# A change to a kernel

A Trainium2 kernel in raw Bass. Each change is traced through the code before it is run; then its result is given, and at the end why.

## The inputs

From the reference program:

~~~python
D_MODEL = 2048
BATCH = 1
SEQ = 256
DEPTH = 1
DEC_BATCH = 8
DEC_SEQ = 1
PAST_LEN = 2048
PAGE_SIZE = 128
S5_WIDTH = D_MODEL // 2
S5_GROUP = 16
S5_GROUPS = S5_WIDTH // S5_GROUP
S5_STATE = 64
HG_WIDTH = D_MODEL // 2
HG_HEAD_DIM = 128
HG_HEADS = HG_WIDTH // HG_HEAD_DIM
HG_CHUNK = 64
SPLIT_SIZES = (S5_WIDTH, HG_WIDTH, HG_WIDTH, HG_WIDTH, HG_WIDTH, D_MODEL, D_MODEL)
IN_COLS = sum(SPLIT_SIZES)
SPLIT_POINTS = tuple(np.cumsum(SPLIT_SIZES)[:-1].tolist())
N_GROUPS = 4
EXPERTS_PER_GROUP = 8
N_EXPERTS = N_GROUPS * EXPERTS_PER_GROUP
TOP_K = 2
D_EXPERT = 256
PLE_DIM = 256
DEEPNORM_ALPHA = (2 * DEPTH) ** 0.25
DEEPNORM_BETA = (8 * DEPTH) ** -0.25
LN_EPS = 1e-5
RMS_EPS = 1e-6
DT_MIN = 1e-3
DT_MAX = 1e-1
kernel_name = "s5_hgrn2_gated_parallel_hiermoe_decoder_step"
F32 = jnp.float32
~~~

The reference program's inputs, by name, type and shape:

~~~text
x_prompt: float32 [1, 256, 2048]
x_sample: float32 [8, 1, 2048]
p_prompt: float32 [1, 1, 256, 256]
p_sample: float32 [1, 8, 1, 256]
state_s5_re: float32 [1, 8, 64, 64]
state_s5_im: float32 [1, 8, 64, 64]
state_hgrn: float32 [1, 8, 8, 128, 128]
w_in: float32 [1, 2048, 9216]
s5_lambda_re: float32 [1, 64, 64]
s5_lambda_im: float32 [1, 64, 64]
s5_log_dt: float32 [1, 64]
s5_b_re: float32 [1, 64, 64, 16]
s5_b_im: float32 [1, 64, 64, 16]
s5_c_re: float32 [1, 64, 16, 64]
s5_c_im: float32 [1, 64, 16, 64]
s5_d: float32 [1, 1024]
s5_w_glu: float32 [1, 1024, 1024]
hg_lower_bounds: float32 [1, 1024]
hg_norm_gain: float32 [1, 128]
w_branch_a: float32 [1, 1024, 2048]
w_branch_b: float32 [1, 1024, 2048]
w_out: float32 [1, 2048, 2048]
ln1_gain: float32 [1, 2048]
ln1_bias: float32 [1, 2048]
w_group_router: float32 [1, 2048, 4]
b_group_router: float32 [1, 4]
w_expert_router: float32 [1, 2048, 32]
b_expert_router: float32 [1, 32]
w_exp_gate: float32 [1, 32, 2048, 256]
w_exp_up: float32 [1, 32, 2048, 256]
w_exp_down: float32 [1, 32, 256, 2048]
w_ple_proj: float32 [1, 256, 2048]
w_ple_gate: float32 [1, 2048, 2048]
ln2_gain: float32 [1, 2048]
ln2_bias: float32 [1, 2048]
~~~

## The kernel

This version passes the check below. Parts that the changes do not touch are left out, as marked.

~~~python
from contextlib import ExitStack
import numpy as np
import concourse.bass as bass
from concourse import mybir
F32 = mybir.dt.float32
F32R = mybir.dt.float32r
I32 = mybir.dt.int32
U32 = mybir.dt.uint32
ALU = mybir.AluOpType
ACT = mybir.ActivationFunctionType
AX_X = mybir.AxisListType.X
P = 128
D = 2048
KD = D // P
T = 256
NB = 8
NT = T + NB
# ... lines 18 to 24 left out
NEXP = GROUPS * EPG
RM = 10
FIXED = 4
# ... lines 28 to 40 stand in the diff
C_MASK = C_RS + 512
C_END = C_MASK + 8 * 128
def shape_constants():
# ... lines 44 to 62 left out
BLK_IN, BLK_GLU, BLK_BB, BLK_BA, BLK_O, BLK_END = 0, 18, 20, 24, 28, 32
N_IN, N_GLU, N_BB, N_BA, N_O, N_END = 0, 72, 76, 84, 92, 108
# ... lines 65 to 69 left out
def build(nc, t, outs):
# ... lines 71 to 73 left out
    R_XT = R_CONST + 17920
    R_Z = R_XT + KD * NT * 4
# ... lines 76 to 79 left out
    R_AR = R_HI + RH * 8192
    assert R_AR + 59520 <= end
    used_const = [R_CONST]
    def at(name, off, shape, dt=F32):
        return nc.alloc_sbuf_tensor_at(name, shape, dt, offset=off)
    def const(name, shape, dt=F32):
        size = 4
        for s in shape[1:]:
            size *= s
        off = used_const[0]
        used_const[0] = off + (size + 31) // 32 * 32
        assert used_const[0] <= R_XT, name
        return at(name, off, shape, dt)
    ident = const("ident", [P, 128])
    lowtri = const("lowtri", [P, 128])
    iota = const("iota", [P, 128])
    ones = const("ones", [P, 128])
# ... lines 97 to 117 left out
    rstd = const("rstd", [P, 3])
    nmr = const("nmr", [P, 3])
# ... lines 120 to 181 left out
    YAL = at("YAL", R_AR + 3 * ZSZ, [P, KW, NT], F32R)
    YBH = at("YBH", R_AR + 4 * ZSZ, [P, KW, NT], F32R)
    YBL = at("YBL", R_AR + 5 * ZSZ, [P, KW, NT], F32R)
# ... lines 185 to 191 stand in the diff
    ptok = at("ptok", R_AR + 52416, [P, 3, 256])
    HT = at("HT", R_XT, [P, KD, NT])
    plebuf = at("plebuf", sigtmp_at, [P, 4, NT])
    atok = at("atok", R_Z, [P, 3, D])
    hH = at("hH", R_AR + 24576, [P, 2, KD, 128], F32R)
    hL = at("hL", R_AR, [P, 2, KD, 128], F32R)
    hS = at("hS", R_AR + 52384, [P, KD, 128], F32R)
# ... lines 199 to 204 left out
    Xg = at("Xg", R_Z + 24576, [P, KD, 256])
# ... lines 206 to 212 left out
    logT = at("logT", R_Z + 40960, [36, NT])
# ... lines 214 to 240 left out
    total = at("total", o + 3584, [P, NEXP])
    choice = at("choice", o + 3712, [P, 2, 3, NEXP])
    spot = at("spot", o + 4480, [P, 2, 3, NEXP])
# ... lines 244 to 249 stand in the diff
    rank = const("rank", [P, 3, NEXP])
    flagf = const("flagf", [P, 2])
    flag = const("flag", [P, 1], I32)
    order = const("order", [P, NEXP], I32)
    with ExitStack() as ctx:
        def sem(name):
            return ctx.enter_context(nc.semaphore(name))
        bank = [ctx.enter_context(nc.psum_tensor(f"bank{n}", [P, 512], F32)) for n in range(8)]
# ... lines 258 to 260 left out
        ln_ld, p_ld, r_ld, ln2_ld = sem("ln1_loaded"), sem("p_loaded"), sem("router_loaded"), sem("ln2_loaded")
        landed = [sem(f"chunk_landed{s}") for s in range(RD)]
        m_land = [sem(f"expert_chunk_landed{n}") for n in range(RM)]
        hi_done, lo_done, chunk_used = sem("high_done"), sem("low_done"), sem("chunk_used")
        acc_ready = sem("tile_summed")
        acc_read = [sem(f"bank{m}_read") for m in range(4)]
        sig_ready = sem("sigmoid_ready")
        misc_ready = sem("side_bank_ready")
        misc_read = {b: sem(f"side_bank{b}_read") for b in (4, 5, 6, 7)}
        chain = sem("vector_chain")
        xh_done, xt_done = sem("x_high_done"), sem("x_split_done")
        a_hi, a_lo, a_raw = sem("act_high"), sem("act_low"), sem("act_raw")
        s_ones = sem("ones_set")
# ... lines 274 to 283 left out
        h_kts, h_blk, h_new = sem("hg_k_decayed"), sem("hg_v_spread"), sem("hg_state_new")
        h_stq = [sem("hg_state_in0"), sem("hg_state_in1")]
        h_sto = [sem("hg_state_out0"), sem("hg_state_out1")]
# ... lines 287 to 295 stand in the diff
        oh_ready, sel_ready, flag_ready = sem("groups_chosen"), sem("selection_ready"), sem("flag_ready")
        order_ready = sem("expert_order_ready")
        ple_sum, ple_sig = sem("ple_gate_summed"), sem("ple_sigmoid_done")
# ... lines 299 to 305 stand in the diff
        final_vectors = sem("final_vectors_there")
        f_var, f_sq, f_nmr, f_norm = (sem("final_variance"), sem("final_deviation"), sem("final_scalars"),
# ... lines 308 to 310 left out
        def chunk(n):
            def view(w, kq, cb, nk, nc_):
# ... lines 313 to 335 left out
        misc = {}
# ... lines 337 to 339 left out
        def ple_places(cb, kqs):
            for kq in kqs:
                m_at["pg", cb, kq] = len(m_size)
                m_size.append(16)
            if 3 in kqs:
                m_at["pp", cb] = len(m_size)
                m_size.append(16)
        def down_places(rnd, g):
            for h in range(2):
# ... lines 349 to 355 stand in the diff
                    for i in range(len(experts)):
                        m_at["g", rnd, g, s, i] = len(m_size)
                        m_size.append(32)
                    if rnd == 0 and g in PLE_AT:
                        ple_places(PLE_AT[g], PLE_SLICE.get(s, ()))
# ... lines 361 to 365 left out
        def gate_up_done(eng, rnd, g):
            eng.wait_ge(m_used, m_at["g", rnd, g, 3, len(PLANS[rnd][g]) - 1] + 1)
        def down_done(eng, rnd, g, h):
            eng.wait_ge(m_used, m_at["d", rnd, g, h, len(PLANS[rnd][g]) - 1] + 1)
        def group_before(rnd, g):
            return (rnd, g - 1) if g else (rnd - 1, len(PLANS[rnd - 1]) - 1)
        def by_k(x):
            return x.rearrange("p (k f) -> p k f", k=KD)
        def by_feature(x):
            return x.rearrange("p (k f) -> p f k", k=KD)
        def side_read(eng, name):
            n, b, use = misc[name]
            eng.wait_ge(misc_read[b], use)
        def summed(eng, blk, m):
# ... lines 380 to 382 left out
            for b0, n0, kqs in ((BLK_O, N_O, 4), (BLK_BA, N_BA, 2), (BLK_BB, N_BB, 2),
                                (BLK_GLU, N_GLU, 2), (BLK_IN, N_IN, 4)):
                if blk >= b0:
                    eng.wait_ge(chunk_used, n0 + kqs * (blk - b0 + 1))
# ... lines 387 to 389 left out
        def _(pe):
            ring = [4, 5, 6, 7]
            def side(name):
                b = ring[0]
                ring.append(ring.pop(0))
                uses[b] += 1
                misc[name] = (len(misc), b, uses[b])
                if uses[b] > 1:
                    pe.wait_ge(misc_read[b], uses[b] - 1)
                return bank[b]
            def stored(name):
                side_read(pe, name)
            def mm(out, w, x, start, stop):
                return nc.tensor.matmul(out, w, x, start=start, stop=stop)
# ... lines 404 to 457 left out
            def hgrn(hg, p):
# ... lines 459 to 473 left out
                if p <= 7:
# ... lines 475 to 478 left out
                    for hp in range(2):
# ... lines 480 to 482 left out
                        for q in range(4):
                            hh, c = 2 * hp + q // 2, q % 2
                            cs = slice(c * 128, (c + 1) * 128)
# ... lines 486 to 541 left out
            for c in range(N_GLU):
# ... lines 543 to 590 left out
                if c == S5_END:
# ... lines 592 to 603 left out
                    last.then_inc(misc_ready, 1)
# ... lines 605 to 614 left out
            def dense(n0, n1, blk0, kqs, xh, xl, after=None, parts=(0, 0)):
                for n in range(n0, n1):
                    kq, blk = (n - n0) % kqs, blk0 + (n - n0) // kqs
                    if n - n0 < parts[1]:
                        pe.wait_ge(a_lo, parts[0] + kq)
# ... lines 620 to 632 left out
            for k in range(2):
# ... lines 634 to 636 left out
                last.then_inc(misc_ready, 1)
            def to_tokens(name, src, ready):
                def go(j):
                    pe.wait_ge(ready, j + 1)
                    for tt, (t0, tn) in enumerate(TOK):
                        b = side((name, j, tt))
                        for q in range(4):
                            last = nc.tensor.transpose(b[0:tn, q * 128:(q + 1) * 128],
                                                       src[:, 4 * j + q, t0:t0 + tn], ident[:, :])
# ... lines 646 to 669 stand in the diff
                last.then_inc(misc_ready, 1)
            def fixed_counts():
                b = side("fixed")
                pe.wait_ge(oh_ready, 2)
                for tt, (t0, tn) in enumerate(TOK):
                    cs = slice(tt * FIXED, (tt + 1) * FIXED)
# ... lines 676 to 680 left out
                last.then_inc(misc_ready, 1)
            def counts():
                b = side("rank")
                pe.wait_ge(oh_ready, 3)
                for tt, (t0, tn) in enumerate(TOK):
                    cs = slice(tt * NEXP, (tt + 1) * NEXP)
                    for s in range(tt):
                        mm(b[0:tn, cs], ones[:, 0:tn], mem[:, s], s == 0, False)
                    mm(b[0:tn, cs], lowtri[0:tn, 0:tn], mem[0:tn, tt], tt == 0, True)
                for tt, (t0, tn) in enumerate(TOK):
                    last = mm(b[:, 3 * NEXP:4 * NEXP], ones[0:tn, :], mem[0:tn, tt], tt == 0, tt == 2)
                last.then_inc(misc_ready, 1)
            downs = [0]
            ples = [0]
# ... lines 695 to 700 stand in the diff
                c = m_at["pg", cb, kq]
# ... lines 702 to 711 stand in the diff
                    if kq == 3 and m < 3:
                        last.then_inc(ple_sum, 1)
                last.then_inc(m_used, 1)
            def ple_projection(cb):
                c = m_at["pp", cb]
                m_landed(pe, c)
                for m in range(4):
                    pe.wait_ge(ple_sig, 4 * cb + m + 1)
                    for k in range(2):
                        last = mm(bank[m][:, 0:NT], mslot[c % RM][:, k * 512 + m * 128:k * 512 + (m + 1) * 128],
                                  pT[:, k], k == 0, k == 1)
                    if m < 3:
                        last.then_inc(ple_prod, 1)
                last.then_inc(m_used, 1)
                ples[0] += 1
            def ple_tokens(cb):
                pe.wait_ge(ple_mul, 4 * cb + 4)
                for tt, (t0, tn) in enumerate(TOK):
                    b = side(("ple", cb, tt))
                    for q in range(4):
                        last = nc.tensor.transpose(b[0:tn, q * 128:(q + 1) * 128], plebuf[:, q, t0:t0 + tn],
                                                   ident[:, :])
# ... lines 734 to 745 stand in the diff
                sel = [selm[:, buf, 0, cols].bitcast(F32), selm[:, buf, 1, cols].bitcast(F32),
                       sels[0:NB, buf, cols].bitcast(F32)]
                b = side(("st", rnd, g))
                for tt, (t0, tn) in enumerate(TOK):
                    last = nc.tensor.transpose(b[:, t0:t0 + tn], sel[tt], ident[0:tn, 0:tn])
                last.then_inc(misc_ready, 1)
                b = side(("cg", rnd, g))
                for tt, (t0, tn) in enumerate(TOK):
                    e0 = PLANS[rnd][g][0]
                    last = mm(b[:, 0:ne], sel[tt], comb[0:tn, tt, e0:e0 + ne], tt == 0, tt == 2)
                last.then_inc(misc_ready, 1)
            def gather(rnd, blk, u):
                b, buf = side(("ga", rnd, blk, u)), blk % 2
# ... lines 759 to 767 left out
                last.then_inc(misc_ready, 1)
            def scatter(rnd, g, nb):
# ... lines 770 to 772 left out
                for tt, (t0, tn) in enumerate(TOK):
                    b = side(("sc", rnd, g, nb, tt))
                    mm(b[0:tn, :], SelT[:, g % 2, t0:t0 + tn], outh[:, nb % 2, :], True, False)
                    mm(b[0:tn, :], SelT[:, g % 2, t0:t0 + tn], outl[:, nb % 2, :], False, True).then_inc(misc_ready, 1)
# ... lines 777 to 821 left out
            def turn(rnd, g):
# ... lines 823 to 827 left out
                last.then_inc(misc_ready, 1)
            def expert_round(rnd):
                groups = len(PLANS[rnd])
                if rnd == 0:
                    ring[:] = [5, 6, 7]
                    pe.wait_ge(split_done, 3)
# ... lines 834 to 847 stand in the diff
                            gather(rnd, nxt, 2 * s)
                            gather(rnd, nxt, 2 * s + 1)
                        if s == 2:
                            slots(rnd, g)
                        if rnd == 0 and g in PLE_AT:
                            for kq in PLE_SLICE.get(s, ()):
# ... lines 854 to 869 left out
            more = pe.value_load(flag[0:1, 0:1], min_val=0, max_val=1)
# ... lines 871 to 874 left out
        def _(sp):
# ... lines 876 to 896 left out
            for i in range(2):
                cs = slice(i * D // 2, (i + 1) * D // 2)
# ... lines 899 to 927 left out
            def ple_load(cb, kqs):
                for kq in kqs:
                    c = m_at["pg", cb, kq]
                    slot_free(c)
                    sp.dma_start(mslot[c % RM].rearrange("p (k n) -> p k n", k=4),
                                 t["w_ple_gate"][0].rearrange("(p k) n -> p k n", p=P)[
                                     :, 4 * kq:4 * kq + 4, cb * 512:(cb + 1) * 512]).then_inc(m_land[c % RM], 16)
                if 3 in kqs:
                    c = m_at["pp", cb]
                    slot_free(c)
                    sp.dma_start(mslot[c % RM][:, 0:1024].rearrange("p (k n) -> p k n", k=2),
                                 t["w_ple_proj"][0].rearrange("(k p) n -> p k n", p=P)[
                                     :, :, cb * 512:(cb + 1) * 512]).then_inc(m_land[c % RM], 16)
            def expert_round(rnd):
# ... lines 942 to 963 left out
                for g in range(len(plan)):
# ... lines 965 to 968 left out
                    for s in range(4):
                        gate_up_load(g, s)
                        if rnd == 0 and g in PLE_AT:
                            ple_load(PLE_AT[g], PLE_SLICE.get(s, ()))
                    if g:
                        down_load(g - 1)
                down_load(len(plan) - 1)
# ... lines 976 to 982 stand in the diff
            with sp.If(more > 0):
                for rnd in range(1, len(PLANS)):
                    expert_round(rnd)
            y = outs
            for tt in NORM_ORDER:
                t0, tn = TOK[tt]
                sp.wait_ge(*((f_out, tt + 1) if tt < 2 else (f_small, 1)))
                dst = y[0][0, t0:t0 + tn, :] if tt < 2 else y[1].rearrange("b a d -> (b a) d")
                sp.dma_start(dst, atok[0:tn, tt, :]).then_inc(y_out, 16)
            sp.wait_ge(y_out, 48)
        @block.gpsimd
        def _(pool):
            def state_view(x, h):
                return x[0, :, h].rearrange("b k v -> k b v")
            for k in range(KD):
                side_read(pool, ("x", k))
                nc.gpsimd.tensor_tensor(XL[:, k, :], XT[:, k, :], XH[:, k, :].bitcast(F32),
                                        ALU.subtract).then_inc(xt_done, 1)
# ... lines 1001 to 1023 left out
            for h in range(HEADS):
# ... lines 1025 to 1027 left out
                if h + 2 < HEADS:
                    pool.wait_ge(misc_ready, misc[("o", hg, hh)][0] + 1)
# ... lines 1030 to 1038 left out
            pool.dma_start(ptok[0:NB, 2, :], t["p_sample"][0].rearrange("b a c -> (b a) c")).then_inc(p_ld, 32)
            pool.wait_ge(chunk_used, N_BA)
            pool.dma_start(wrr[:, :, 0:4], t["w_group_router"][0].rearrange("(p k) g -> p k g", p=P)).then_inc(
                r_ld, 16)
            pool.dma_start(wrr[:, :, 4:36], t["w_expert_router"][0].rearrange("(p k) g -> p k g", p=P)).then_inc(
# ... lines 1044 to 1071 stand in the diff
            def side(name):
                n, b, use = misc[name]
                act.wait_ge(misc_ready, n + 1)
                return bank[b], misc_read[b]
            for k in range(KD):
                b, read = side(("x", k))
                nc.scalar.activation(XH[:, k, :], b[:, 0:NT], ACT.Copy).then_inc(xh_done, 1)
            act.wait_ge(s_par, 48)
            nc.scalar.activation(dtn[:, :], dtn[:, :], ACT.Exp).then_inc(dt_exp, 1)
            def high(n):
                s = split_count(n)
                act.wait_ge(landed[n % RD], 16 * (n // RD + 1))
                if s >= RH:
                    prev = n - RH if n - RH >= N_GLU or n < N_GLU else 4 * SPLIT_IN - RH + (n - N_GLU)
                    act.wait_ge(chunk_used, prev + 1)
                nc.scalar.activation(hi[:, s % RH, :], raw[:, n % RD, :], ACT.Copy).then_inc(hi_done, 1)
            def hgrn(hg, p):
                if p == 0:
                    for n, name in enumerate((("v", hg, 0), ("v", hg, 1), ("sv", hg), ("sk", hg))):
                        b, read = side(name)
                        if n < 2:
                            nc.scalar.activation(vtok[:, n].rearrange("p h v -> p (h v)"), b[:, :],
                                                 ACT.Copy).then_inc(read, 1)
                        else:
                            nc.scalar.activation((svtok, sktok)[n - 2][:, :], b[0:NB, :], ACT.Copy).then_inc(
                                read, 1)
                if p == 8:
                    for c in range(2):
                        b, read = side(("k", hg, c))
                        nc.scalar.activation(ktok[:, c].rearrange("p h v -> p (h v)"), b[:, :],
                                             ACT.Copy).then_inc(read, 1)
                if p == 9:
                    b, read = side(("S", hg, 0))
                    nc.scalar.activation(S0[:, :, :].rearrange("p h v -> p (h v)"), b[:, :],
                                         ACT.Copy).then_inc(read, 1)
# ... lines 1107 to 1111 left out
                if p == 14:
                    act.wait_ge(h_ms, hg + 1)
                    nc.scalar.activation(rr[:, 1, :], rr[:, 0, :], ACT.Sqrt).then_inc(h_sqrt, 1)
            high(0)
            for c in range(N_GLU):
# ... lines 1117 to 1129 left out
                if c == 5 or c == 6:
                    for ri in range(2):
                        for half in range(2):
                            b, read = side((c, ri, half))
                            dst = (BBT, CT)[c - 5][:, ri, half * 4:half * 4 + 4, :].rearrange("p k n -> p (k n)")
                            nc.scalar.activation(dst, b[:, :], ACT.Copy,
                                                 scale=-1.0 if c == 6 and ri else 1.0).then_inc(read, 1)
# ... lines 1137 to 1145 left out
                if c % 4 == 3:
                    for m in range(4):
# ... lines 1148 to 1158 left out
                        if z == 5 and j == 0:
                            act.wait_ge(chunk_used, 4 * SPLIT_IN)
                        dst = (U, Q, FG, IV, G)[z][:, j] if z < 5 else (
                            GA[:, J - 5 * KW] if J < 5 * KW + KD else GB[:, J - 5 * KW - KD])
                        nc.scalar.activation(dst, src, ACT.Copy if z in (0, 3) else ACT.Sigmoid).then_inc(
                            acc_read[m], 1)
            def bulk(xh, xraw, ready):
                act.wait_ge(*ready)
                nc.scalar.activation(xh, xraw, ACT.Copy).then_inc(a_hi, 1)
# ... lines 1168 to 1173 left out
            for n in range(N_GLU, N_END):
# ... lines 1175 to 1182 left out
                if n < N_BB and n % 2 == 1:
                    blk, b0 = (n - N_GLU) // 2, BLK_GLU
                    for m in range(4):
                        summed(act, BLK_GLU + blk, m)
                        k = 2 * KW + 4 * blk + m
                        act.wait_ge(acc_read[(m + 2) % 4], b0 + blk + (m >= 2))
                        nc.scalar.activation(sigtmp[:, k % 2, :], bank[m][:, 0:NT], ACT.Sigmoid).then_inc(
                            sig_ready, 1)
                if n == N_O:
                    for k in range(2):
                        b, read = side(f"p{k}")
                        nc.scalar.activation(pT[:, k, :], b[:, 0:NT], ACT.Copy).then_inc(read, 1)
                def to_htok(j):
                    for tt, (t0, tn) in enumerate(TOK):
                        b, read = side(("h", j, tt))
                        act.wait_ge(stat_done, 3 * j + tt + 1)
                        nc.scalar.activation(by_feature(htok[0:tn, tt, :])[:, 32 * j:32 * j + 32, :],
                                             b[0:tn, :].rearrange("p (f k) -> p f k", k=KD),
# ... lines 1201 to 1227 stand in the diff
            nc.scalar.activation(rsm[:, :, 1], rsm[:, :, 0], ACT.Exp).then_inc(r_exp2, 1)
            def ple_sigmoid(cb):
                if cb:
                    act.wait_ge(misc_ready, misc["ple", cb - 1, 2][0] + 1)
                for m in range(4):
                    if m < 3:
                        act.wait_ge(ple_sum, 3 * cb + m + 1)
# ... lines 1235 to 1241 stand in the diff
                b, read = side(("cg", rnd, g))
                ne = len(PLANS[rnd][g])
                width = 128 // ne
                for i in range(ne):
                    rows = slice(width * i, width * (i + 1))
                    last = nc.scalar.activation(combg[rows, g % 2:g % 2 + 1], b[rows, i:i + 1], ACT.Copy)
# ... lines 1248 to 1255 stand in the diff
                        down_done(act, rnd, g, nb // 2)
                    if nb >= 2:
                        act.wait_ge(misc_ready, misc["sc", rnd, g, nb - 2, 2][0] + 1)
                    elif first_group[rnd] + g:
                        act.wait_ge(misc_ready, misc[("sc", *group_before(rnd, g), nb + 2, 2)][0] + 1)
                    else:
                        act.wait_ge(sel_ready, 2)
                    nc.scalar.activation(outh[:, nb % 2, :], bank[nb][:, :], ACT.Copy).then_inc(out_high, 1)
            def silu(rnd, g):
                gate_up_done(act, rnd, g)
                nc.scalar.activation(gsil[:, :], bank[4][:, 0:FE], ACT.Silu).then_inc(silu_done, 1)
            def turn(rnd, g):
                b, read = side(("hid", rnd, g))
                nc.scalar.activation(hidT[:, :, :].rearrange("p j s -> p (j s)"), b[:, 0:256], ACT.Copy).then_inc(
# ... lines 1270 to 1294 left out
            more = act.value_load(flag[0:1, 0:1], min_val=0, max_val=1)
# ... lines 1296 to 1298 left out
            for i, tt in enumerate(NORM_ORDER):
# ... lines 1300 to 1303 left out
                nc.scalar.activation(atok[0:tn, tt, :], atok[0:tn, tt, :], ACT.Identity,
                                     bias=nmr[0:tn, tt:tt + 1], scale=rstd[0:tn, tt:tt + 1]).then_inc(f_norm, 1)
        @block.vector
        def _(dve):
# ... lines 1308 to 1315 left out
            def side(name):
                n, b, use = misc[name]
                dve.wait_ge(misc_ready, n + 1)
                return bank[b], misc_read[b]
# ... lines 1320 to 1495 left out
            def level(hg, i):
# ... lines 1497 to 1502 left out
                def half(x, u):
# ... lines 1504 to 1872 left out
            for n in range(N_GLU, N_END):
# ... lines 1874 to 1887 left out
                if n < N_BB and n % 2 == 1:
                    blk = (n - N_GLU) // 2
                    for m in range(4):
# ... lines 1891 to 1894 left out
                        last.then_inc(acc_read[m], 1)
                    dve.wait_ge(acc_read[3], BLK_GLU + blk + 1)
                    v.memset(told, 0.0).then_inc(a_raw, 1)
                if N_BB <= n < N_BA and n % 2 == 1:
                    for m in range(4):
                        J = 4 * ((n - N_BB) // 2) + m
                        summed(dve, BLK_BB + J // 4, m)
                        v.tensor_tensor(GB[:, J, :], bank[m][:, 0:NT], GB[:, J, :], ALU.mult).then_inc(
                            acc_read[m], 1)
                if N_BA <= n < N_O and n % 2 == 1:
                    blk = (n - N_BA) // 2
                    for m in range(4):
                        J = 4 * blk + m
                        summed(dve, BLK_BA + blk, m)
                        v.tensor_tensor(GA[:, J, :], bank[m][:, 0:NT], GA[:, J, :], ALU.mult).then_inc(
                            acc_read[m], 1)
                    js = slice(4 * blk, 4 * blk + 4)
                    for m in range(4):
                        dve.wait_ge(acc_read[m], BLK_BA + blk + 1)
# ... lines 1914 to 1916 left out
                if N_O <= n and (n - N_O) % 4 == 3:
                    for m in range(4):
                        J = n - N_O - 3 + m
                        summed(dve, BLK_O + J // 4, m)
                        v.scalar_tensor_tensor(out=XT[:, J, :], in0=XT[:, J, :], scalar=ALPHA,
                                               in1=bank[m][:, 0:NT], op0=ALU.mult, op1=ALU.add).then_inc(
                            acc_read[m], 1)
                    for m in range(4):
                        dve.wait_ge(acc_read[m], BLK_O + (n - N_O) // 4 + 1)
                    v.memset(told, 0.0).then_inc(hpre, 1)
                if n == N_END - 1:
# ... lines 1928 to 1932 left out
                    for tt, (t0, tn) in enumerate(TOK):
                        deviations(tt, tn)
                    settle()
                    v.memset(told, 0.0).then_inc(ln_var, 1)
                    dve.wait_ge(ln_sq, 1)
                    link(v.reciprocal(rstd[:, :], rstd[:, :]))
# ... lines 1939 to 1973 stand in the diff
            def ple_product(cb):
                for m in range(4):
                    if m < 3:
                        dve.wait_ge(ple_prod, 3 * cb + m + 1)
                    else:
                        dve.wait_ge(m_used, m_at["pp", cb] + 1)
                    v.tensor_tensor(plebuf[:, m, :], bank[m][:, 0:NT], plebuf[:, m, :], ALU.mult).then_inc(
                        ple_mul, 1)
            def ple_add(cb):
                for tt, (t0, tn) in enumerate(TOK):
                    b, read = side(("ple", cb, tt))
                    cs = slice(cb * 512, (cb + 1) * 512)
# ... lines 1986 to 1994 stand in the diff
                    cs = slice(nb * 512, (nb + 1) * 512)
                    v.tensor_tensor(atok[0:tn, tt, cs], atok[0:tn, tt, cs], b[0:tn, :], ALU.add).then_inc(read, 1)
                if nb == 3:
                    for tt in range(3):
                        side_read(dve, ("sc", rnd, g, nb, tt))
            def store(rnd, g, nb):
# ... lines 2001 to 2015 stand in the diff
                v.scalar_tensor_tensor(out=hid[:, :], in0=bank[4][:, FE:2 * FE], scalar=combg[:, g % 2:g % 2 + 1],
                                       in1=gsil[:, :], op0=ALU.mult, op1=ALU.mult).then_inc(hid_done, 1)
            def expert_round(rnd):
                groups = len(PLANS[rnd])
                if rnd:
                    for tt, (t0, tn) in enumerate(TOK):
                        for cs, taken in ((slice(0, WIDE), 64), (slice(WIDE, NEXP), 64 if rnd > 1 else 32)):
                            link(v.tensor_scalar(rank[0:tn, tt, cs], rank[0:tn, tt, cs], -float(taken), None,
                                                 ALU.add))
                    settle()
                    dve.wait_ge(misc_ready, misc["cg", rnd - 1, len(PLANS[rnd - 1]) - 1][0] + 1)
                    select(rnd, 0)
# ... lines 2028 to 2034 stand in the diff
                    if rnd == 0 and g in PLE_AT:
                        ple_product(PLE_AT[g])
# ... lines 2037 to 2042 stand in the diff
            with dve.If(more > 0):
                for rnd in range(1, len(PLANS)):
                    expert_round(rnd)
                dve.wait_ge(ln2_ld, 32 * len(PLANS))
# ... lines 2047 to 2051 left out
            def final_statistics(i):
# ... lines 2053 to 2059 left out
                v.tensor_scalar(rstd[0:tn, tt:tt + 1], mv[0:tn, tt, 1:2], LN_EPS, None, ALU.add).then_inc(f_var, 1)
            def final_scalars(i):
# ... lines 2062 to 2064 left out
                final_link(v.reciprocal(rstd[0:tn, tt:tt + 1], rstd[0:tn, tt:tt + 1]))
                dve.wait_ge(tail, done[0])
                v.scalar_tensor_tensor(out=nmr[0:tn, tt:tt + 1], in0=mv[0:tn, tt, 0:1], scalar=-1.0,
                                       in1=rstd[0:tn, tt:tt + 1], op0=ALU.mult, op1=ALU.mult).then_inc(f_nmr, 1)
            def final_gain_bias(i):
                tt = NORM_ORDER[i]
                dve.wait_ge(f_norm, i + 1)
                v.tensor_tensor(atok[:, tt, :], atok[:, tt, :], ln2[:, 0, :], ALU.mult).then_inc(gained, 1)
                dve.wait_ge(gained, 2 + i)
                v.tensor_tensor(atok[:, tt, :], atok[:, tt, :], ln2[:, 1, :], ALU.add).then_inc(f_out, 1)
            dve.wait_ge(ln2_ld, 32)
            v.memset(told, 0.0).then_inc(final_vectors, 1)
            final_statistics(0)
            final_scalars(0)
# ... lines 2079 to 2104 left out
~~~

## The check

Each version is built for the chip and then run in the instruction-level simulator with its race detector on. The run must end, and the outputs must be finite and agree with the reference within bounds. A version can fail by a data race, a semaphore race, a deadlock, NaN or inf, wrong values, a read of memory that it has not written, or a refusal by the build. The simulator fills memory that was never written with NaN and refuses most reads of bytes that still belong to an earlier tile.

## Change 1, to the kernel above

~~~diff
--- before.py
+++ after.py
@@ -28,13 +28,17 @@
 WIDE = 8
 PAIRS = [[2 * g, 2 * g + 1] for g in range(NEXP // 2)]
 QUADS = [[WIDE + 4 * g + i for i in range(4)] for g in range((NEXP - WIDE) // 4)]
-PLANS = [PAIRS[:WIDE // 2] + QUADS] + [PAIRS] * 4
-PLE_AT = {5: 1, 6: 2, 7: 3}
+PLANS = [PAIRS[:2] + QUADS[:2] + PAIRS[2:4] + QUADS[2:]] + [PAIRS] * 4
+PLE_AT = {2: 0, 3: 1, 6: 2, 7: 3}
+REST_AT = 8
 PLE_SLICE = {1: (0,), 2: (1,), 3: (2, 3)}
 ALPHA = 2.0 ** 0.25
 LN_EPS, RMS_EPS = 1e-5, 1e-6
 TOK = [(0, 128), (128, 128), (256, 8)]
 NORM_ORDER = (2, 0, 1)
+NORM_ACT = ((0, 0), (0, 1), (2, 1))
+NORM_DVE = ((2, 0), (1, 0), (1, 1))
+HT_ACT = (9, 11, 13, 15)
 LEVELS = [1, 2, 4, 8, 16, 32, 64]
 C_ID, C_LT, C_IO, C_MJ, C_MC, C_MB, C_CS = 0, 128, 256, 384, 388, 390, 392
 C_RS = 408
@@ -185,7 +189,6 @@
     MH = at("MH", R_Z + ZSZ, [P, KD, NT], F32R)
     ML = at("ML", R_Z + 3 * ZSZ, [P, KD, NT], F32R)
     htok = at("htok", R_AR, [P, 3, D])
-    ln1 = at("ln1", R_AR + 24576, [P, 2, D])
     wrr = at("wrr", R_AR + 40960, [P, KD, 36])
     rbias = at("rbias", R_AR + 47104, [P, 36])
     pT = at("pT", R_AR + 50272, [P, 2, NT])
@@ -244,6 +247,8 @@
     spotid = at("spotid", o + 5248, [P, 2, 3])
     memn = at("memn", o + 5312, [P, 3, NEXP])
     over = at("over", o + 5696, [P, 4])
+    ln1 = const("ln1", [P, 2, KD])
+    warm = const("warm", [P, 1])
     oh = const("oh", [P, 3, GROUPS])
     mem = const("mem", [P, 3, NEXP])
     comb = const("comb", [P, 3, NEXP])
@@ -287,9 +292,10 @@
         h_ms, h_sqrt, h_rstd = sem("hg_ms"), sem("hg_sqrt"), sem("hg_rstd")
         h_fin, h_done = sem("hg_final"), sem("hg_done")
         hpre, stat_done = sem("h_pre_ready"), sem("stats_taken")
-        ln_var, ln_sq, ln_nmr, ln_norm = sem("variance"), sem("deviation"), sem("ln_scalars"), sem("normalized")
+        ln_var, ln_sq, ln_nmr = sem("variance"), sem("deviation"), sem("ln_scalars")
         gained, small_gain = sem("gained"), sem("small_tile_gain")
-        h_ready, h_small = sem("h_ready"), sem("h_small_tile_ready")
+        norm_act, norm_dve = sem("normalized_by_scalar"), sem("normalized_by_vector")
+        logT_done, logT_read = sem("logits_summed"), sem("logits_copied")
         r_exp, r_exp2 = sem("group_exp"), sem("expert_exp")
         gm_neg, e_diff = sem("group_max"), sem("expert_diff")
         comb_ready = sem("weights_ready")
@@ -299,7 +305,6 @@
         ple_prod, ple_mul = sem("ple_projected"), sem("ple_multiplied")
         zeroed, split_done = sem("small_selection_zeroed"), sem("h_split_done")
         h_high = sem("h_tokens_high")
-        base_done = sem("residual_scaled")
         m_used = sem("expert_chunk_used")
         silu_done, hid_done, hidT_done = sem("silu_done"), sem("hidden_done"), sem("hidden_transposed")
         out_high, out_low = sem("expert_out_high"), sem("expert_out_low")
@@ -349,7 +354,6 @@
                 for i in range(len(PLANS[rnd][g])):
                     m_at["d", rnd, g, h, i] = len(m_size)
                     m_size.append(16)
-        ple_places(0, range(4))
         for rnd, plan in enumerate(PLANS):
             for g, experts in enumerate(plan):
                 for s in range(4):
@@ -646,24 +650,32 @@
                         last.then_inc(misc_ready, 1)
                 return go
             dense(N_O, N_END, BLK_O, 4, MH, ML, to_tokens("h", XT, hpre), parts=(6, 4))
-            for k in range(KD):
+            def h_features(k):
                 b = side(("ht", k))
+                if k % 8 == 0:
+                    pe.wait_ge(norm_act, 1 + k // 4)
+                    pe.wait_ge(norm_dve, 2 + k // 8)
                 for tt, (t0, tn) in enumerate(TOK):
-                    if k == 0:
-                        pe.wait_ge(*((h_ready, tt + 1) if tt < 2 else (h_small, 1)))
                     last = nc.tensor.transpose(b[:, t0:t0 + tn], htok[0:tn, tt, k * 128:(k + 1) * 128],
                                                ident[0:tn, 0:tn])
                 last.then_inc(misc_ready, 1)
-            b = side("logT")
-            pe.wait_ge(r_ld, 64)
-            for k in range(KD - 4, KD):
+            def logits(k):
+                if k == 0:
+                    pe.wait_ge(r_ld, 64)
+                    pe.wait_ge(acc_read[3], BLK_END)
                 stored(("ht", k))
+                last = mm(bank[3][0:36, 0:NT], wrr[:, k], HT[:, k], k == 0, k == KD - 1)
+                if k == KD - 1:
+                    last.then_inc(logT_done, 1)
             for k in range(KD):
-                last = mm(b[0:36, 0:NT], wrr[:, k], HT[:, k], k == 0, k == KD - 1)
-            last.then_inc(misc_ready, 1)
+                h_features(k)
+                if k >= 2:
+                    logits(k - 2)
+            logits(KD - 2)
+            logits(KD - 1)
             def logits_by_token():
                 b = side("log")
-                stored("logT")
+                pe.wait_ge(logT_read, 1)
                 for tt, (t0, tn) in enumerate(TOK):
                     last = nc.tensor.transpose(b[0:tn, tt * 36:(tt + 1) * 36], logT[:, t0:t0 + tn],
                                                ident[0:36, 0:36])
@@ -695,6 +707,8 @@
             def banks_free(m):
                 if downs[0]:
                     pe.wait_ge(out_low, 4 * downs[0] - 3 + m)
+                else:
+                    pe.wait_ge(acc_read[m], BLK_END)
                 if ples[0]:
                     pe.wait_ge(ple_mul, 4 * ples[0] - 3 + m)
             def ple_gate(cb, kq):
@@ -702,10 +716,7 @@
                 m_landed(pe, c)
                 for m in range(4):
                     if kq == 0:
-                        if cb:
-                            banks_free(m)
-                        else:
-                            pe.wait_ge(acc_read[m], BLK_END)
+                        banks_free(m)
                     for k in range(4):
                         last = mm(bank[m][:, 0:NT], mslot[c % RM][:, k * 512 + m * 128:k * 512 + (m + 1) * 128],
                                   HT[:, 4 * kq + k], kq == 0 and k == 0, kq == 3 and k == 3)
@@ -734,12 +745,15 @@
                     last.then_inc(misc_ready, 1)
             stored("p0")
             stored("p1")
-            ple_gate(0, 0)
             logits_by_token()
-            for kq in range(1, 4):
-                ple_gate(0, kq)
             fixed_counts()
-            ple_projection(0)
+            def rest(j):
+                for tt, (t0, tn) in enumerate(TOK):
+                    b = side(("rest", j, tt))
+                    for q in range(4):
+                        last = nc.tensor.transpose(b[0:tn, q * 128:(q + 1) * 128], HT[:, 4 * j + q, t0:t0 + tn],
+                                                   ident[:, :])
+                    last.then_inc(misc_ready, 1)
             def slots(rnd, g):
                 ne = len(PLANS[rnd][g])
                 cols, buf = slice(g % 2 * 128, (g % 2 + 1) * 128), g // 2 % 2
@@ -834,14 +848,14 @@
                     pe.wait_ge(zeroed, 3)
                 for u in range(8):
                     gather(rnd, 0, u)
-                if rnd == 0:
-                    ple_tokens(0)
                 for g in range(groups):
                     nxt = g // 2 + 1
                     def between(s):
                         if g >= 2 and s < 2:
                             scatter(rnd, g - 2, 2 * s)
                             scatter(rnd, g - 2, 2 * s + 1)
+                        if (rnd, g) == (0, REST_AT):
+                            rest(s)
                         if (rnd, g, s) == (0, 0, 1):
                             counts()
                         if g % 2 and 2 * nxt < groups:
@@ -976,7 +990,6 @@
                 gate_up_done(sp, rnd, len(plan) - 1)
                 for i, n in enumerate(("ln2_gain", "ln2_bias")):
                     sp.dma_start(ln2[:, i, :], t[n].to_broadcast([P, D])).then_inc(ln2_ld, 16)
-            ple_load(0, range(4))
             expert_round(0)
             sp.wait_ge(flag_ready, 1)
             more = sp.value_load(flag[0:1, 0:1], min_val=0, max_val=1)
@@ -1044,28 +1057,22 @@
                 r_ld, 16)
             pool.dma_start(rbias[:, 0:4], t["b_group_router"].to_broadcast([P, 4])).then_inc(r_ld, 16)
             pool.dma_start(rbias[:, 4:36], t["b_expert_router"].to_broadcast([P, 32])).then_inc(r_ld, 16)
-            pool.wait_ge(chunk_used, N_O)
             for i, n in enumerate(("ln1_gain", "ln1_bias")):
-                pool.dma_start(ln1[:, i, :], t[n].to_broadcast([P, D])).then_inc(ln_ld, 16)
-            pool.wait_ge(ln_ld, 32)
-            pool.wait_ge(ln_norm, 1)
-            small_h, small_y = htok[0:NB, 2, :], atok[0:NB, 2, :]
-            nc.gpsimd.tensor_tensor(by_k(small_h), by_k(small_h), ln1[0:NB, 0, :].rearrange(
-                "p (f k) -> p k f", k=KD), ALU.mult).then_inc(small_gain, 1)
-            pool.wait_ge(small_gain, 1)
-            nc.gpsimd.tensor_tensor(by_k(small_h), by_k(small_h), ln1[0:NB, 1, :].rearrange(
-                "p (f k) -> p k f", k=KD), ALU.add).then_inc(h_small, 1)
+                pool.dma_start(ln1[:, i, :], t[n][0].rearrange("(p k) -> p k", p=P)).then_inc(ln_ld, 16)
+            small_y = atok[0:NB, 2, :]
             pool.wait_ge(chunk_used, N_END)
             nc.gpsimd.memset(hS[:, :, :].bitcast(F32), 0.0).then_inc(zeroed, 1)
             for buf in range(2):
                 nc.gpsimd.memset(sels[:, buf, :].bitcast(F32), 0.0).then_inc(zeroed, 1)
+            for tt in range(3):
+                nc.gpsimd.memset(atok[:, tt, :], 0.0).then_inc(zeroed, 1)
             pool.wait_ge(st_out, 16 * 6)
             for i in range(2):
                 pool.wait_ge(h_sto[i], 16 * 4)
             pool.wait_ge(final_vectors, 1)
             pool.wait_ge(f_norm, 1)
             nc.gpsimd.tensor_tensor(small_y, small_y, ln2[0:NB, 0, :], ALU.mult).then_inc(small_gain, 1)
-            pool.wait_ge(small_gain, 2)
+            pool.wait_ge(small_gain, 1)
             nc.gpsimd.tensor_tensor(small_y, small_y, ln2[0:NB, 1, :], ALU.add).then_inc(f_small, 1)
         @block.scalar
         def _(act):
@@ -1201,27 +1208,33 @@
                                              ACT.Copy).then_inc(read, 1)
                 if N_O + 4 < n < N_END and (n - N_O) % 4 == 1:
                     to_htok((n - N_O) // 4 - 1)
+                if n == N_O:
+                    act.wait_ge(s_ones, 1)
+                    nc.scalar.activation(warm[:, :], ones[:, 0:1], ACT.Sqrt)
                 if n == N_END - 1:
                     to_htok(3)
                     act.wait_ge(ln_var, 1)
                     nc.scalar.activation(rstd[:, :], rstd[:, :], ACT.Sqrt).then_inc(ln_sq, 1)
                     act.wait_ge(ln_nmr, 1)
-                    for tt in NORM_ORDER:
+                    for tt, half in NORM_ACT:
                         tn = TOK[tt][1]
-                        nc.scalar.activation(htok[0:tn, tt, :], htok[0:tn, tt, :], ACT.Identity,
-                                             bias=nmr[0:tn, tt:tt + 1], scale=rstd[0:tn, tt:tt + 1]).then_inc(
-                            ln_norm, 1)
-            for k in range(0, KD, 2):
-                b, read = side(("ht", k))
-                nc.scalar.activation(HT[:, k, :], b[:, 0:NT], ACT.Copy).then_inc(read, 1)
-            b, read = side("logT")
-            nc.scalar.activation(logT[:, :], b[0:36, 0:NT], ACT.Copy).then_inc(read, 1)
-            act.wait_ge(h_ready, 2)
-            act.wait_ge(h_small, 1)
+                        x = htok[0:tn, tt, 1024 * half:1024 * (half + 1)]
+                        nc.scalar.activation(x, x, ACT.Identity, bias=nmr[0:tn, tt:tt + 1],
+                                             scale=rstd[0:tn, tt:tt + 1]).then_inc(norm_act, 1)
+            act.wait_ge(norm_dve, 1)
+            act.wait_ge(norm_act, 3)
             act.wait_ge(zeroed, 1)
             nc.scalar.activation(hS[0:NB], by_k(htok[0:NB, 2, :]), ACT.Copy).then_inc(h_high, 1)
+            act.wait_ge(norm_dve, 3)
             for tt in range(2):
                 nc.scalar.activation(hH[:, tt], by_k(htok[:, tt, :]), ACT.Copy).then_inc(h_high, 1)
+            act.wait_ge(ln_ld, 32)
+            for k in HT_ACT:
+                b, read = side(("ht", k))
+                nc.scalar.activation(HT[:, k, :], b[:, 0:NT], ACT.Identity, bias=ln1[:, 1, k:k + 1],
+                                     scale=ln1[:, 0, k:k + 1]).then_inc(read, 1)
+            act.wait_ge(logT_done, 1)
+            nc.scalar.activation(logT[:, :], bank[3][0:36, 0:NT], ACT.Copy).then_inc(logT_read, 1)
             act.wait_ge(gm_neg, 1)
             nc.scalar.activation(gex[:, :, :], gex[:, :, :], ACT.Exp).then_inc(r_exp, 1)
             act.wait_ge(e_diff, 1)
@@ -1235,7 +1248,6 @@
                     else:
                         act.wait_ge(m_used, m_at["pg", cb, 3] + 1)
                     nc.scalar.activation(plebuf[:, m, :], bank[m][:, 0:NT], ACT.Sigmoid).then_inc(ple_sig, 1)
-            ple_sigmoid(0)
             def slots(rnd, g):
                 b, read = side(("st", rnd, g))
                 nc.scalar.activation(SelT[:, g % 2, :], b[:, 0:NT], ACT.Copy).then_inc(read, 1)
@@ -1248,8 +1260,11 @@
                 last.then_inc(read, 1)
             def gather(rnd, blk, u):
                 b, read = side(("ga", rnd, blk, u))
-                nc.scalar.activation(Xg[:, 2 * u:2 * u + 2, :].rearrange("p k s -> p (k s)"),
-                                     b[:, :], ACT.Copy).then_inc(read, 1)
+                for k in range(2 * u, 2 * u + 2):
+                    cs = slice(k % 2 * 256, k % 2 * 256 + 256)
+                    last = nc.scalar.activation(Xg[:, k, :], b[:, cs], ACT.Identity, bias=ln1[:, 1, k:k + 1],
+                                                scale=ln1[:, 0, k:k + 1])
+                last.then_inc(read, 1)
             def store(rnd, g):
                 for nb in range(4):
                     if nb % 2 == 0:
@@ -1939,35 +1954,37 @@
                     settle()
                     v.scalar_tensor_tensor(out=nmr[:, :], in0=mv[:, :, 0], scalar=-1.0, in1=rstd[:, :],
                                            op0=ALU.mult, op1=ALU.mult).then_inc(ln_nmr, 1)
-                    dve.wait_ge(ln_ld, 32)
-                    for i, tt in enumerate(NORM_ORDER):
-                        if tt < 2:
-                            dve.wait_ge(ln_norm, i + 1)
-                            v.tensor_tensor(by_k(htok[:, tt, :]), by_k(htok[:, tt, :]), ln1[:, 0, :].rearrange(
-                                "p (f k) -> p k f", k=KD), ALU.mult).then_inc(gained, 1)
-                            dve.wait_ge(gained, tt + 1)
-                            v.tensor_tensor(by_k(htok[:, tt, :]), by_k(htok[:, tt, :]), ln1[:, 1, :].rearrange(
-                                "p (f k) -> p k f", k=KD), ALU.add).then_inc(h_ready, 1)
-            for k in range(1, KD, 2):
-                b, read = side(("ht", k))
-                v.tensor_copy(HT[:, k, :], b[:, 0:NT]).then_inc(read, 1)
-            for tt in range(3):
-                tn = TOK[tt][1]
-                if tt == 2:
-                    dve.wait_ge(h_small, 1)
-                v.tensor_scalar(atok[0:tn, tt, :].rearrange("p (f k) -> p f k", k=KD),
-                                by_feature(htok[0:tn, tt, :]), ALPHA, None, ALU.mult).then_inc(base_done, 1)
-            dve.wait_ge(h_high, 1)
-            v.tensor_tensor(hS[32:32 + NB], by_k(htok[0:NB, 2, :]), hS[0:NB].bitcast(F32),
-                            ALU.subtract).then_inc(split_done, 1)
-            dve.wait_ge(split_done, 1)
-            dve.wait_ge(base_done, 3)
+                    dve.wait_ge(ln_nmr, 1)
+                    for tt, half in NORM_DVE:
+                        tn = TOK[tt][1]
+                        x = htok[0:tn, tt, 1024 * half:1024 * (half + 1)]
+                        v.tensor_scalar(x, x, rstd[0:tn, tt:tt + 1], nmr[0:tn, tt:tt + 1], ALU.mult,
+                                        ALU.add).then_inc(norm_dve, 1)
+            def h_low(tt, half):
+                ks = slice(8 * half, 8 * half + 8)
+                dve.wait_ge(h_high, tt + 2)
+                dve.wait_ge(misc_ready, misc["ht", 8 * half + 7][0] + 1)
+                v.tensor_tensor(hL[:, tt, ks], by_k(htok[:, tt, :])[:, ks], hH[:, tt, ks].bitcast(F32),
+                                ALU.subtract).then_inc(split_done, 1)
+            dve.wait_ge(ln_ld, 32)
+            for k in range(KD):
+                if k not in HT_ACT:
+                    b, read = side(("ht", k))
+                    v.tensor_scalar(HT[:, k, :], b[:, 0:NT], ln1[:, 0, k:k + 1], ln1[:, 1, k:k + 1], ALU.mult,
+                                    ALU.add).then_inc(read, 1)
+                if k == 5:
+                    dve.wait_ge(h_high, 1)
+                    v.tensor_tensor(hS[32:32 + NB], by_k(htok[0:NB, 2, :]), hS[0:NB].bitcast(F32),
+                                    ALU.subtract).then_inc(split_done, 1)
+                if k == 8:
+                    h_low(0, 0)
+                if k == 10:
+                    h_low(1, 0)
+            h_low(0, 1)
+            h_low(1, 1)
+            dve.wait_ge(split_done, 5)
             groups_of_tokens()
             experts_of_tokens()
-            for tt in range(2):
-                dve.wait_ge(h_high, tt + 2)
-                v.tensor_tensor(hL[:, tt], by_k(htok[:, tt, :]), hH[:, tt].bitcast(F32),
-                                ALU.subtract).then_inc(split_done, 1)
             fixed_ranks()
             order_of_experts()
             weights_of_tokens()
@@ -1986,9 +2003,16 @@
                     v.tensor_tensor(atok[0:tn, tt, cs], atok[0:tn, tt, cs], b[0:tn, :], ALU.add).then_inc(read, 1)
                 for tt in range(3):
                     side_read(dve, ("ple", cb, tt))
-            ple_product(0)
-            ple_add(0)
             ranks()
+            def rest(j):
+                for tt, (t0, tn) in enumerate(TOK):
+                    b, read = side(("rest", j, tt))
+                    x = atok[0:tn, tt, :].rearrange("p (f k) -> p k f", k=KD)[:, 4 * j:4 * j + 4, :]
+                    v.scalar_tensor_tensor(out=x, in0=b[0:tn, :].rearrange("p (k f) -> p k f", k=4), scalar=ALPHA,
+                                           in1=x, op0=ALU.mult, op1=ALU.add).then_inc(read, 1)
+                if j == 3:
+                    for tt in range(3):
+                        side_read(dve, ("rest", j, tt))
             def scatter(rnd, g, nb):
                 for tt, (t0, tn) in enumerate(TOK):
                     b, read = side(("sc", rnd, g, nb, tt))
@@ -2001,15 +2025,20 @@
                 dve.wait_ge(out_high, 4 * (first_group[rnd] + g) + nb + 1)
                 v.tensor_tensor(outl[:, nb % 2, :], bank[nb][:, :], outh[:, nb % 2, :].bitcast(F32),
                                 ALU.subtract).then_inc(out_low, 1)
-            def give_back(rnd, g):
+            def give_back(rnd, g, more=False):
                 store(rnd, g, 0)
                 store(rnd, g, 1)
                 scatter(rnd, g, 0)
                 store(rnd, g, 2)
                 scatter(rnd, g, 1)
+                if more:
+                    rest(0)
                 store(rnd, g, 3)
                 scatter(rnd, g, 2)
                 scatter(rnd, g, 3)
+                if more:
+                    for j in range(1, 4):
+                        rest(j)
             def hidden(rnd, g):
                 dve.wait_ge(silu_done, first_group[rnd] + g + 1)
                 side_read(dve, ("cg", rnd, g))
@@ -2028,7 +2057,7 @@
                     select(rnd, 1)
                 for g in range(groups):
                     if g >= 2:
-                        give_back(rnd, g - 2)
+                        give_back(rnd, g - 2, (rnd, g) == (0, REST_AT))
                     hidden(rnd, g)
                     if g % 2 and 2 * (g // 2 + 2) < groups:
                         select(rnd, g // 2 + 2)
@@ -2037,6 +2066,7 @@
                         ple_add(PLE_AT[g])
                 give_back(rnd, groups - 2)
                 give_back(rnd, groups - 1)
+            dve.wait_ge(zeroed, 6)
             expert_round(0)
             dve.wait_ge(flag_ready, 1)
             more = dve.value_load(flag[0:1, 0:1], min_val=0, max_val=1)
~~~

### Trace

1. The hunks, in order:
   - Constants: `PLANS` reordered (10 groups in round 0), `PLE_AT` now 2, 3, 6, 7, plus `REST_AT`, `NORM_ACT`, `NORM_DVE`, `HT_ACT`.
   - Memory: `ln1` shrinks from `[P, 2, D]` in the arena to a const `[P, 2, KD]`; const `warm` is added.
   - Semaphores: `ln_norm`, `h_ready`, `h_small`, `base_done` go; `norm_act`, `norm_dve`, `logT_done`, `logT_read` come.
   - PE: transposes are interleaved with logits in bank 3, `banks_free` changes, PLE block 0 moves into the groups, `rest(j)` is added.
   - SP: the early `ple_load(0, ...)` goes.
   - Pool: `ln1` loads per feature, the small tile's gain and bias go, `atok` is memset, the `small_gain` wait drops from 2 to 1.
   - ACT: warm-up Sqrt, half-tile normalizing, gain and bias in HT and Xg evacuation.
   - DVE: half-tile normalizing, the `gained` loop goes, `h_low`, `rest`, a wait on `zeroed` 6.

2. Is the gain layout right? `to_htok` puts column c of the feature order at f = c // 16, k = c % 16, stored at k*128+f. Transposing block k gives HT[p, k] = feature 16p+k. `"(p k) -> p k"` loads gain[16p+k] into ln1[p, k], so they match. Both readers wait for `ln_ld` 32, which is two DMAs of 16. The two consts add 128 + 32 bytes; the total cannot be formed from the printed lines.

3. Are the half tiles normalized before they are read? ACT does (0,0), (0,1), (2,1); DVE does (2,0), (1,0), (1,1). At k=0 PE waits for act ≥ 1 and dve ≥ 2, which gives (0,0), (2,0), (1,0). At k=8 it waits for act ≥ 3 and dve ≥ 3, which is everything. The hS copy waits for dve 1 and act 3, both halves of tile 2; hH waits for dve 3. DVE touches htok after `ln_sq`, which ACT raises behind its `to_htok` copies; the Trainium skill's TensorE page gives ACT a strict FIFO. This closes.

4. Does `h_low` destroy htok too early? hL[:, tt] and htok[:, tt] both start at R_AR + 8192*tt with the same k*128+f order, so each subtract is in place. `h_low(0, 0)` waits for `h_high` 2 (hH of tile 0 copied) and for ht 7; it touches blocks 0..7 only. `h_low(1, 1)` waits for `h_high` 3 and ht 15. `split_done` runs to 1 + 4 = 5, as waited. Closed.

5. Can the PE, DVE and ACT loops lock here? PE at k=11 runs ht 11, then logits(9), which needs ACT's read of ht 9. ACT gets there after its hH copies, which need `norm_dve` 3 and stand behind ACT's waits for `norm_act` 3 and `zeroed` 1. DVE at k=8 needs `h_high` 2, which does not depend on later PE work. k=15 resolves likewise. Bank 3 is taken after `acc_read[3]` reaches BLK_END = 32, and DVE evacuates every BLK_O tile. logT waits for `logT_done`. No cycle.

6. Does Pool's memset of atok collide? atok covers R_Z to R_Z+24576. MH lies at R_Z+8448, 16896 bytes long, so it overlaps. Pool waits for `chunk_used` N_END, after the last matmul on MH. `zeroed` counts 1 + 2 + 3 = 6, and DVE waits for 6 before round 0. All rows get zeros before accumulation.

7. Is `rest` ordered with scatter on the same atok columns? Rest(0) touches strided columns across the whole row, including those scatter 1 has just written. The ring is [5, 6, 7]: sc(nb=1, tt) and rest(0, tt) use the same bank, so PE waits for that scatter's `misc_read` before filling rest, and DVE waits for rest's `misc_ready`. Scatter 2 follows rest(0) the same way. After scatter 3 come `side_read`s. PE order sc0, sc1, rest0, sc2, sc3, rest1, rest2, rest3 matches DVE order. HT is still alive: it lies from R_XT to R_Z, and no hunk writes there after the HT evacuation. The views (k f) against (f k) agree.

8. Do empty slots now matter? Xg = bias there instead of 0, but their combg is 0 and SiLU of a finite value is finite, so the hidden value is 0. The gather halves use columns 0..255 and 256..511 for k even and odd. Closed.

9. PLE block 0 at group 2: `banks_free` uses `out_low` when downs exist, else `acc_read`; blocks run 0, 1, 2, 3, so `3*cb` counts hold. The placements and SP loads come from the same `PLE_AT` conditions.

10. The removed blocks carried counts; which later waits relied on them? `small_gain` was raised once by Pool's first-layer block and once in the tail; the tail wait is lowered from 2 to 1, which matches. `gained` was raised in the removed DVE loop by `ALU.mult).then_inc(gained, 1)` for tt = 0 and tt = 1, with waits `tt + 1`, so the loop started at 0 and left it at 2. The tail is unchanged: `v.tensor_tensor(atok[:, tt, :], ..., ln2[:, 0, :], ALU.mult).then_inc(gained, 1)` followed by `dve.wait_ge(gained, 2 + i)`.

11. By hand before the change: NORM_ORDER = (2, 0, 1), tile 2 is Pool's, so `final_gain_bias` runs for i = 1 and 2. At i=1 `gained` goes 2 → 3 and the wait is for 3; at i=2 it goes 3 → 4 and the wait is for 4. After the change: at i=1 it goes 0 → 1 and the wait is still for 3. The second increment sits behind this wait on the same DVE stream. No hunk adds an increment of `gained`, and the old exact counts 1, 2, 3, 4 leave no room for a hidden contributor before these waits without making them loose. DVE stops there.

12. What follows? `f_out` is never raised by DVE, so SP, whose NORM_ORDER loop waits for `f_out` 1 after the small tile, waits for ever too. The hang depends on no data or schedule. Steps 2 to 9 give no earlier race or wrong read; the unseen const total and R_Z scratch remain small risks. The forecast is a deadlock in the final gain and bias stage.

Verdict before the run: it deadlocks (chance of passing: 3 in 100).

### Result

The version failed with a data race.

~~~text
RaceCondition: Single-core race (core 0)
READ(comb_192) without proper synchronization with prior op WRITE(comb_192) which is DVE instruction #1245, but this READ is only synchronized with DVE instructions through #1237.
Prior Instruction I-30541 : DVE TensorTensor wait:S[vector_chain]>=829 out=[dt.float32@comb_192_set:[[96, 128], [1, 96]]] in=[dt.float32@spot_184_set:[[192, 128], [1, 96]], dt.float32@spot_184_set+96:[[192, 128], [1, 96]]] op=AluOpType.add  update:S[weights_ready]++1
Current Instruction I-5563 :  PE Matmult wait:S[side_bank6_read]>=48 out=[dt.float32@bank6_set:[[512, 128], [1, 2]]] in=[dt.float32@comb_192_set:[[96, 128], [1, 2]], dt.float32@selm_143_set:[[1024, 128], [1, 128]]] start_tensor_calc=True stop_tensor_calc=False tile_size=(128, 128) tile_position=(0, 0) 
~~~

## Trying a fix

The message has PE Matmult I-5563 read `comb_192` while PE is ordered only after DVE #1237; DVE #1245 writes all 96 columns and raises `weights_ready`. The reader is the `("cg", 0, 0)` product in `slots`, which has no wait for `comb`. Formerly PE ran `ple_tokens(0)` first; its `ple_mul` wait covered `ple_product(0)`, behind `weights_of_tokens()`. Dropping that call set the race off. A repair must order PE after the write; `slots` is the narrowest place, since gathers need no weights. The likely single `comb_ready` increment is #1245's. Two more stale counts need mending: `split_done` now reaches 5 while PE waits for 3, and `gained` starts the tail at 0 instead of 2, as steps 10 and 11 found.

~~~diff
--- before.py
+++ after.py
@@ -765,4 +765,5 @@
                 last.then_inc(misc_ready, 1)
                 b = side(("cg", rnd, g))
+                pe.wait_ge(comb_ready, 1)
                 for tt, (t0, tn) in enumerate(TOK):
                     e0 = PLANS[rnd][g][0]
@@ -845,5 +846,5 @@
                 if rnd == 0:
                     ring[:] = [5, 6, 7]
-                    pe.wait_ge(split_done, 3)
+                    pe.wait_ge(split_done, 5)
                     pe.wait_ge(zeroed, 3)
                 for u in range(8):
@@ -2101,5 +2102,5 @@
                 dve.wait_ge(f_norm, i + 1)
                 v.tensor_tensor(atok[:, tt, :], atok[:, tt, :], ln2[:, 0, :], ALU.mult).then_inc(gained, 1)
-                dve.wait_ge(gained, 2 + i)
+                dve.wait_ge(gained, i)
                 v.tensor_tensor(atok[:, tt, :], atok[:, tt, :], ln2[:, 1, :], ALU.add).then_inc(f_out, 1)
             dve.wait_ge(ln2_ld, 32)
~~~

PE now reads `comb` only after the write that raises `weights_ready`, and DVE can reach that write without `counts()` or later PE work, so no cycle should arise. The tail waits become 1 and 2, matching its own increments. The main risks are an earlier increment of `comb_ready` in the left-out `weights_of_tokens`, and another ordering that the removed first PLE block supplied in left-out lines. Both weigh moderately. Chance of passing: 76 in 100.

The patched version passed the check.

The pass bears out the `comb` wait and the `gained` counts together; no hunk was tested alone, and the patched version was not run on a chip. It cures the faults and holds back the `cg` product and the PE work queued behind it; the raised `split_done` wait can hold back only the gathers and what follows them. That the `split_done` count of 3 needed mending is unsupported: DVE has `dve.wait_ge(split_done, 5)` before `groups_of_tokens()`, and PE's `pe.wait_ge(oh_ready, 2)` likely already covers all five. The single `comb_ready` increment was a guess at left-out lines.

## Why change 1 failed

The rule is in the Trainium skill's overview page: engines run in parallel and only semaphores order them. Before the change these lines were protected by a wait meant for something else, `pe.wait_ge(ple_mul, 4 * cb + 4)`; `pe.wait_ge(oh_ready, 3)` in `counts` concerns `mem`.

For the second fault the rule is that a wait for at least a count passes only if increments that add up to that count can come before it. `gained` lost the two that the first-layer loop supplied.

A chip has the same unordered read. If PE got there early, it would take whatever `comb` held before DVE's write; how often was not run.

The trace in hindsight. No step visited `slots` or the deleted `ple_tokens(0)`; step 1 does not list the call. Step 10 asked about removed blocks but followed only the counts of `small_gain` and `gained`. Step 9 closed PLE block 0 on "`3*cb` counts hold", without asking what the old `ple_mul` wait also ordered. Step 12's "Steps 2 to 9 give no earlier race" rested on that gap. The printed order `weights_of_tokens()`, `ple_product(0)` on DVE, and `ple_tokens(0)` before the first group on PE, showed it.

Steps 10 and 11 recount the `gained` hang correctly. This second fault is in the failing version, but the race was reported first, so the hang was not run. The patched version does not have it: its third hunk waits for `i`, which is 1 and 2. The ranking was wrong, as the hang lies in the tail and the race in group 0.

To carry over. When a change moves or deletes a stage that carried a cross-engine wait, list every earlier read and write of the signalling engine that the wait also ordered. Check that each later access that conflicts with one is still ordered by another wait, and add a wait where it is not. A certain hang in the tail does not outrank a race near the start.
